# A change to a kernel

A Trainium2 kernel in raw Bass. Each change is traced through the code before it is run; then its result is given, and at the end why.

## The inputs

From the reference program:

~~~python
D_MODEL = 2048
BATCH = 1
SEQ = 256
DEPTH = 1
DEC_BATCH = 8
DEC_SEQ = 4
PAST_LEN = 2048
PAGE_SIZE = 128
N_HEADS = 16
N_KV_HEADS = 4
HEAD_DIM = 64
Q_GROUP = N_HEADS // N_KV_HEADS
ATTN_WIDTH = N_HEADS * HEAD_DIM
KV_WIDTH = N_KV_HEADS * HEAD_DIM
WINDOW = 128
ATTN_BLOCK = 128
ROPE_THETA = 10000.0
POOL_WINDOWS = (2, 4, 8, 16)
N_POOL_GROUPS = 4
POOL_WIDTH = D_MODEL // 2
POOL_GROUP = POOL_WIDTH // N_POOL_GROUPS
POOL_OUT_GROUP = D_MODEL // N_POOL_GROUPS
POOL_HIST = max(POOL_WINDOWS) - 1
IN_WIDTH = ATTN_WIDTH + 2 * KV_WIDTH + POOL_WIDTH + 2 * D_MODEL
PEER_HEADS = 8
N_KEYS = 128
N_EXPERTS = N_KEYS * N_KEYS
D_KEY = 256
HALF_KEY = D_KEY // 2
PEER_TOPK = 16
PEER_CHUNK = 128
ALPHA = (2.0 * DEPTH) ** 0.25
BETA = (8.0 * DEPTH) ** -0.25
LN_EPS = 1e-5
NEG_INF = -1e30
kernel_name = 'hybrid_pool_swa_peer_decode_step'
_drawn_inputs = setup_inputs
def setup_inputs(seed: int = 0) -> dict:
    key = jax.random.key(seed)
    ks = jax.random.split(key, 24)
    f32 = jnp.float32
    buf = min(WINDOW, PAST_LEN)
    nrm = lambda k, shape, scale: jax.random.normal(k, shape, f32) * scale
    return {
        'x_prompt': nrm(ks[0], (BATCH, SEQ, D_MODEL), 1.0),
        'x_sample': nrm(ks[1], (DEC_BATCH, DEC_SEQ, D_MODEL), 1.0),
        'cache_k': nrm(ks[2], (DEC_BATCH, buf, N_KV_HEADS, HEAD_DIM), 1.0),
        'cache_v': nrm(ks[3], (DEC_BATCH, buf, N_KV_HEADS, HEAD_DIM), 1.0),
        'state_pool': nrm(ks[4], (DEC_BATCH, POOL_HIST, POOL_WIDTH), 1.0),
        'w_in': nrm(ks[5], (D_MODEL, IN_WIDTH), D_MODEL ** -0.5),
        'b_in': nrm(ks[6], (IN_WIDTH,), 0.02),
        'attn_sinks': nrm(ks[7], (N_HEADS,), 0.5),
        'w_attn_br': nrm(ks[8], (ATTN_WIDTH, D_MODEL), ATTN_WIDTH ** -0.5),
        'w_pool': nrm(ks[9], (N_POOL_GROUPS, POOL_GROUP, POOL_OUT_GROUP), POOL_GROUP ** -0.5),
        'pool_scale': 1.0 + nrm(ks[10], (N_POOL_GROUPS, POOL_OUT_GROUP), 0.1),
        'w_out': nrm(ks[11], (D_MODEL, D_MODEL), BETA * D_MODEL ** -0.5),
        'ln1_g': 1.0 + nrm(ks[12], (D_MODEL,), 0.02),
        'ln1_b': nrm(ks[13], (D_MODEL,), 0.02),
        'w_query': nrm(ks[14], (D_MODEL, PEER_HEADS * D_KEY), D_MODEL ** -0.5),
        'sub_keys': nrm(ks[15], (PEER_HEADS, 2, N_KEYS, HALF_KEY), HALF_KEY ** -0.5),
        'peer_u': nrm(ks[16], (N_EXPERTS, D_MODEL), D_MODEL ** -0.5),
        'peer_v': nrm(ks[17], (N_EXPERTS, D_MODEL), BETA),
        'ln2_g': 1.0 + nrm(ks[18], (D_MODEL,), 0.02),
        'ln2_b': nrm(ks[19], (D_MODEL,), 0.02),
    }
def setup_inputs(seed=0):
    import zlib
    import numpy as np
    out = dict(_drawn_inputs(seed))
    spreads = {}
    factors = {'b_in': 2.763, 'attn_sinks': 8.0, 'ln2_g': 2.841, 'ln2_b': 2.912}
    for name, (base, spread) in spreads.items():
        noise = np.random.default_rng([zlib.crc32(name.encode()), seed]).standard_normal(out[name].shape)
        drawn = base * np.exp(spread * noise) if base else spread * noise
        out[name] = __import__('jax').numpy.asarray(drawn.astype(out[name].dtype))
    for name, factor in factors.items():
        out[name] = (out[name] * factor).astype(out[name].dtype)
    return out
~~~

## The kernel

This version passes the check below. Parts that the changes do not touch are left out, as marked.

~~~python
from contextlib import ExitStack
import numpy as np
import concourse.bass as bass
from concourse import mybir
F32 = mybir.dt.float32
F32R = mybir.dt.float32r
U32 = mybir.dt.uint32
ALU = mybir.AluOpType
ACT = mybir.ActivationFunctionType
AX_X = mybir.AxisListType.X
P = 128
D = 2048
# ... lines 13 to 15 left out
T = SEQ + NS
# ... lines 17 to 24 left out
PH, NK, HK, TOPK = 8, 128, 128, 16
# ... lines 26 to 29 left out
KT = D // P
HU = KT * P // 2
CH = 3
TC = T // CH
NHALF = 2 * PH
PHASES = {"u": (8, 1), "kv": (4, 1), "q": (8, 1), "gates": (32, 1), "pool": (2, 8), "attn": (8, 2),
          "out": (16, 1), "query": (16, 1), "peer_u": (128, 1), "peer_v": (128, 2)}
UNIT0, OUT0 = {}, {}
_u = _o = 0
for _name, (_n, _k) in PHASES.items():
    UNIT0[_name], OUT0[_name] = _u, _o
    _u += _n
    _o += _n * _k
UNITS = _u
BLOCKS = 16
ACT_EV0 = {"u": 0, "kv": 8, "q": 12, "gates": 20, "query": 52, "peer_u": 68}
DVE_EV0 = {"pool": 0, "attn": 16, "out": 32, "peer_v": 48}
NORM_EV0 = DVE_EV0["out"], DVE_EV0["peer_v"] + 16 * (BLOCKS - 1)
SAMPLE_UNITS = 8
HEAD_UNITS = (32 - SAMPLE_UNITS) // QG
# ... lines 50 to 59 left out
FIRST_UNITS = 4
PIECES = 8
W8 = KT * P // PIECES
ROT = (0, 1, 3, 4)
KEY_BANK = (2, 5)
TW = T + 8
# ... lines 66 to 102 left out
class Tally:
    def __init__(self, sem):
        self.sem, self.base, self.k = sem, 0, 0
    def inc(self, instruction):
        instruction.then_inc(self.sem, 1)
# ... lines 108 to 112 left out
    def stop(self, n):
        assert self.k == self.per, (self.k, self.per)
        self.base, self.k = 0, self.saved + n * self.per
def layer(nc, xT, w_in, w_pool, w_attn, w_out, w_query, keysT, peer_u, peer_v, vecs, consts,
# ... lines 117 to 119 left out
    with ctx:
        def sb(name, shape, dt=F32):
            return ctx.enter_context(nc.sbuf_tensor(name, shape, dt))
        def sem(name):
            return ctx.enter_context(nc.semaphore(name))
# ... lines 125 to 136 left out
        gb = sb("query_of_g_b", [P, 2, 2])
        with (nc.sbuf_tensor("g_stage", [P, 2, P, TG], F32) as gs,
              nc.sbuf_tensor("gate_T", [P, T], F32) as gT,
              nc.sbuf_tensor("gate_hi", [P, T], F32R) as gh,
              nc.sbuf_tensor("gate_lo", [P, T], F32R) as gl):
            pass
        bh = sb("b_hi", [P, KT, TW], F32R)
        bl = sb("b_lo", [P, KT, TW], F32R)
        head = 2 * 4 * T + 2 * 2 * 8 * T
# ... lines 146 to 151 stand in the diff
            assert off + n <= F.shape[1], (off, shape, F.shape)
            ap = F[:, off:off + n]
            names = "abcd"[:len(shape)]
            if len(shape) > 1:
                ap = ap.rearrange(f"p ({' '.join(names)}) -> p {' '.join(names)}",
                                  **dict(zip(names, shape)))
            return ap, off + n
        GG, o_front = carve(0, 32, T)
        RAW2, _ = carve(0, 2, KT * P)
        WH2, WL2 = (t.rearrange("p k t -> p (k t)")[:, 0:2 * KT * P].rearrange("p (u n) -> p u n", u=2)
                    for t in (bh, bl))
# ... lines 163 to 165 left out
        for _ in range(2):
# ... lines 167 to 180 left out
        RT[1], _ = carve(o_front + 8 * (16 + SEQ) + 8 * DB * 20, 4, T)
# ... lines 182 to 186 left out
        VS, o2 = carve(o2, KW)
        SX, o2 = carve(o2, 4, 8)
        QW, o2 = carve(o2, 2, QG, NS)
        PS, o = carve(o_front, 2, 4, P)
        QS, o = carve(o, 2, T)
        SP_, o = carve(o, 4, 2 * WIN)
# ... lines 193 to 202 stand in the diff
        CI, o = carve(o, CH, PH, TOPK)
        X1, o = carve(o, CH, PH, TOPK)
        X2, o = carve(o, CH, PH, TOPK)
        GA, o = carve(o, CH, PH, TOPK)
        I1, o = carve(o, CH, PH, TOPK)
        I2, o = carve(o, CH, PH, TOPK)
        CS1, o = carve(o, CH, PH, 1)
        SC, TV, TI, CV, CI, LS, X1, X2, GA, I1, I2, CS1 = (
            t[0:TC] for t in (SC, TV, TI, CV, CI, LS, X1, X2, GA, I1, I2, CS1))
        MEAN, o = carve(o, T)
        AB, o_ab = carve(o_st, 2, 8, T)
        GB, o_ab = carve(o_ab, 2, WITH, 8 * TG)
        assert o_ab == head
        I1T, o_ab = carve(max(o, o_ab + 6 * TOKS * P), T)
        I2T, o_ab = carve(o_ab, T)
        GS, o_ab = carve(o_ab, TOKS, P)
        ps = ctx.enter_context(nc.psum_tensor("ps", [P, 8, 512], F32))
        SB4 = ps[:, 2:6, :]
        TB = ps[:, 6, :]
        OB = ps[:, 7, :]
        SUM, SUMSQ = ps[:, 2, 0:T], ps[:, 5, 0:T]
        LNP = (OB[:, 0:T], ps[:, 2, 0:T])
        TMP, RSTD = ps[:, 5, 0:T], TB[:, 0:T]
        STAT = ps[0:TOK3, 3, 0:3], ps[0:TOK3, 4, 0:3]
        S3 = GG[0:TOK3, 29, 128:146].rearrange("p (n c) -> p n c", c=3)
        RP, RP1 = ps[0:TOK3, 4, 3:6], ps[0:TOK3, 4, 6:9]
# ... lines 229 to 233 left out
        def V(name):
            return vec[:, VEC[name][0]:VEC[name][1]]
        loaded = [sem(f"half_loaded_{n}") for n in range(4)]
        hi_ready, lo_ready = sem("hi_ready"), sem("lo_ready")
        outs_done = sem("outs_done")
        ev_act, ev_dve = sem("evicted_by_act"), sem("evicted_by_dve")
        x_loaded = [sem(f"x_loaded_{n}") for n in range(8)]
        w_loaded = [[sem(f"first_w_loaded_{q}_{u}") for u in range(FIRST_UNITS)] for q in range(PIECES)]
        w0_hi, w0_lo = sem("first_w_hi"), sem("first_w_lo")
        vec_in = sem("vec_in")
        x_hi, x_lo = sem("x_hi_ready"), sem("x_lo_ready")
        consts_in, caches_in, state_in, keys_in, x_again = (
            sem(n) for n in ("consts_in", "caches_in", "state_in", "keys_in", "x_again"))
        d_split, k_rope, q_rope = sem("pooled_split"), sem("k_rotated"), sem("q_rotated")
        q_side = sem("sample_q_side_by_side")
        dve = sem("dve_order")
        v_turned, v_copied = sem("v_turned"), sem("v_copied")
        sc_cache, sc_copied, sc_turned = sem("s_cache_scores"), sem("s_scores_copied"), sem("s_scores_turned")
        s_sm, s_exp, s_prob = sem("s_shifted"), sem("s_exp"), sem("s_probs")
        s_pt, s_ptc, s_pv, s_oh, s_ol = (sem(n) for n in (
            "s_probs_turned", "s_probs_copied", "s_pv", "s_o_hi", "s_o_lo"))
        h_q, h_scores, h_sm, h_exp, h_prob = (sem(n) for n in (
            "h_q_staged", "h_scores", "h_shifted", "h_exp", "h_probs"))
        h_pt, h_ptc, h_pv, h_oh, h_ol = (sem(n) for n in (
            "h_probs_turned", "h_probs_copied", "h_pv", "h_o_hi", "h_o_lo"))
        ln_pe, ln_dve, n_aff, n_hi, n_lo = (sem(n) for n in (
            "ln_pe", "ln_dve", "ln_scaled", "h_hi", "h_lo"))
        n_full, y_affine = sem("h_ready"), sem("y_affine_by_dve")
        ln_mean, ln_pcentred = sem("ln_mean"), sem("ln_centred_by_pool")
        ln_centred, ln_var, ln_sqrt, y_normed = (sem(n) for n in (
# ... lines 264 to 270 stand in the diff
        oh_ready, g_ev, g_stored = sem("onehots_ready"), sem("gates_evicted"), sem("gates_stored")
        a_stored = [sem("gelu_stored_0"), sem("gelu_stored_1")]
        blk_in = [sem("block_in_0"), sem("block_in_1")]
        act_ready, y_init = sem("gated_ready"), sem("y_init")
        stored, u_stored, kv_stored = sem("outputs_stored"), sem("u_stored"), sem("kv_stored")
        ones_set = sem("ones_set")
        u_rows, state_set = sem("u_rows_gathered"), sem("pool_state_set")
# ... lines 278 to 280 left out
        def bc(ap, axis, n):
            a = ap.unsqueeze(axis)
# ... lines 283 to 285 left out
        def block_piece(sp, b, s, n, i=None):
            if n < 2:
                dst, src = AB[:, s, 4 * n:4 * n + 4, :].rearrange("p e t -> p (e t)"), \
                    a_dram[bass.ds(2 * b + n, 1)].rearrange("a p n -> p (a n)")
            else:
                w = slice(0, 5) if n == 2 else slice(5, WITH)
                dst, src = GB[:, s, w, :], g_dram[bass.ds(b, 1), :, w, :].rearrange("a p w n -> p (a w) n")
# ... lines 293 to 297 left out
        def gate_bank(j, t):
            return ps[:, 2 + 2 * (j % 2) + t // 2, 256 * (t % 2):256 * (t % 2) + 256].rearrange(
# ... lines 300 to 304 left out
        def o_tiles(t, m, c):
            return t[:, 8:16, c * P:c * P + P].rearrange("p (a b) t -> p a b t", a=2)[
                :, :, bass.ds(m, 1), :].rearrange("p a b t -> p a (b t)")
# ... lines 308 to 312 left out
        def norm_first(ve, own, link, n, take, scale):
            marks, done = {}, NORM_EV0[n]
            def centre(e):
                ve.wait_ge(ev_dve, done + e + 1)
                ve.scalar_tensor_tensor(out=R[:, e, :], in0=TB[:, 0:T], scalar=-float(KT // 2), in1=R[:, e, :],
                                        op0=ALU.mult, op1=ALU.add).then_inc(shifted, 1)
            def centre_ahead(e):
                marks[e] = own.inc(ve.scalar_tensor_tensor(
                    out=R[:, e, :], in0=TB[:, 0:T], scalar=-float(KT // 2) / scale, in1=R[:, e, :],
                    op0=ALU.mult, op1=ALU.add))
            def add_sum(e):
# ... lines 324 to 330 left out
                else:
                    ve.tensor_tensor(SUMF, SUM, R[:, e, :], ALU.add).then_inc(ln_dve, 1)
            def add_square(e):
# ... lines 334 to 338 left out
                if e < KT - 2:
                    ve.tensor_tensor(SUMSQ, SUMSQ, SQ[:, e % 2], ALU.add).then_inc(sq_added, 1)
                else:
                    ve.tensor_tensor(SQF, SUMSQ, SQ[:, e % 2], ALU.add).then_inc(ln_dve, 1)
# ... lines 343 to 345 left out
                    ve.scalar_tensor_tensor(out=bl[:, e, 0:T], in0=R[:, e, :], scalar=V("g1")[:, e:e + 1],
                                            in1=bh[:, e, 0:T].bitcast(F32), op0=ALU.mult, op1=ALU.subtract)\
# ... lines 348 to 354 left out
            ve.tensor_tensor(FIRST, R[:, 0, :], R[:, 1, :], ALU.add).then_inc(ln_dve, 1)
# ... lines 356 to 371 left out
        def norm_tile(act, n, e):
# ... lines 373 to 376 left out
            if n == 0:
                act.activation(bh[:, e, 0:T], R[:, e, :], ACT.Copy, scale=V("g1")[:, e:e + 1]).then_inc(gr_hi, 1)
        def norm_stats(ve, link):
            ve.wait_ge(ln_pe, 2)
            ve.tensor_copy(MEAN, LNP[0]).then_inc(ln_mean, 1)
# ... lines 382 to 392 left out
        def norm_last(ve, link):
            by_pool = [2 * p + j for p in POOL_PAIRS for j in range(2)]
            own_tiles = [e for e in range(KT) if e not in by_pool]
            def affine(e):
                ve.wait_ge(n_aff, KT + e + 1)
                ve.tensor_scalar(R[:, e, :], R[:, e, :], V("g2")[:, e:e + 1], V("b2")[:, e:e + 1],
                                 ALU.mult, ALU.add).then_inc(y_affine, 1)
            def centre(e):
                ve.tensor_tensor(R[:, e, :], R[:, e, :], LNP[0], ALU.subtract).then_inc(ln_centred, 1)
# ... lines 402 to 415 left out
            ve.tensor_tensor(DIAG, bc(ident[0:TOK3, 0:TOK3], 1, 3), bc(RP1, 2, TOK3), ALU.mult).then_inc(ln_dve, 1)
# ... lines 417 to 419 left out
            for e in range(KT):
# ... lines 421 to 424 left out
                ve.tensor_tensor(R[:, e, :], R[:, e, :], RSTD, ALU.mult).then_inc(n_aff, 1)
# ... lines 426 to 429 left out
        def norm_pool(pool):
            pool.wait_ge(ln_mean, 2)
            for p in POOL_PAIRS:
                r = R[:, 2 * p:2 * p + 2, :]
                pool.tensor_tensor(r, r, bc(MEAN, 1, 2), ALU.subtract).then_inc(ln_pcentred, 1)
# ... lines 435 to 449 left out
        def last_sums(pe):
# ... lines 451 to 467 left out
            pe.matmul(RSTD, ONE, DIAG.rearrange("p c t -> p (c t)"), start=True, stop=True).then_inc(ln_pe, 1)
        def values(pe, c, probs):
            for g in range(KVH):
                r = slice(64 * (g % 2), 64 * (g % 2) + 64)
# ... lines 472 to 477 left out
        def _(sp):
# ... lines 479 to 483 left out
            def stream(src, u0, n, first=0):
                with sp.Fori(0, n // 2) as i:
                    for j in range(2):
                        load(src[first + 2 * i + j], u0, i, j)
            for q in range(PIECES):
                x, s = slice(2 * q, 2 * q + 2), slice(W8 * q, W8 * q + W8)
                sp.dma_start(R[:, x, :], xT[:, x, :]).then_inc(x_loaded[q], 16)
                for u in range(FIRST_UNITS):
                    sp.dma_start(first_w(u, raw, RAW2)[:, s], w_in[u, :, s]).then_inc(w_loaded[q][u], 16)
            sp.dma_start(vec[:, :], vecs).then_inc(vec_in, 16)
            for u in (4, 5):
                for h in range(2):
                    sp.wait_ge(w0_lo, FIRST_UNITS * (4 * h + 3) + u - 3)
# ... lines 497 to 500 left out
            stream(w_in, 6, 18, first=6)
# ... lines 502 to 504 left out
            sp.dma_start(KC, kcT).then_inc(caches_in, 16)
            sp.dma_start(VC, vc).then_inc(caches_in, 16)
            stream(w_in, 24, 28, first=24)
            for n in range(2):
                load(w_pool[n], UNIT0["pool"], 0, n)
            stream(w_attn, UNIT0["attn"], 8)
# ... lines 511 to 520 stand in the diff
            for n in range(2):
                sp.wait_ge(a_stored[n], 33)
            for j in range(8):
                load(peer_u[(BLOCKS - 1) * 8 + j], UNIT0["peer_u"] + (BLOCKS - 1) * 8, 0, j)
                block_piece(sp, j // 4, j // 4, j % 4)
            with sp.Fori(0, BLOCKS // 2 - 1) as i:
                for s in range(2):
                    for j in range(8):
                        load(peer_v[16 * i + 8 * s + j], UNIT0["peer_v"] + 8 * s, 8 * i, j)
                        if j < 4:
                            block_piece(sp, 2 * i + s + 2, s, j, i)
            stream(peer_v, UNIT0["peer_v"] + 112, 16, first=112)
# ... lines 533 to 540 left out
        def _(pool):
            def lower_half(j, h, mark):
                pool.wait_ge(hi_ready, mark)
                s = slice(h * HU, h * HU + HU)
                pool.tensor_tensor(wl[:, j, s], raw[:, j, s], wh[:, j, s].bitcast(F32),
                                   ALU.subtract).then_inc(lo_ready, 1)
            def lower(i, j):
                for h in range(2):
# ... lines 549 to 555 stand in the diff
        @block.scalar
        def _(act):
            def hi(phase, i, j):
                units, per = PHASES[phase]
                act.wait_ge(outs_done, OUT0[phase] + (i + j) * per + 1)
                k = (j + 1) % 2
                for h in range(2):
                    act.wait_ge(loaded[2 * k + h], 16 * ((UNIT0[phase] - FIRST_UNITS) // 2 + (j + 1) // 2 + 1) + i * 8)
                    s = slice(h * HU, h * HU + HU)
                    act.activation(wh[:, k, s], raw[:, k, s], ACT.Copy).then_inc(hi_ready, 1)
            def wait_out(phase, n):
                act.wait_ge(outs_done, OUT0[phase] + n + 2)
            def units(phase, n, first, body, step=2):
                with act.Fori(0, n // step) as i:
                    for j in range(step):
                        hi(phase, first + step * i, j)
                        body(first + step * i, j)
# ... lines 573 to 575 left out
            for q in range(PIECES):
                x, s = slice(2 * q, 2 * q + 2), slice(W8 * q, W8 * q + W8)
                act.wait_ge(x_loaded[q], 16)
                act.activation(ah[:, x, :], R[:, x, :], ACT.Copy).then_inc(x_hi, 1)
                for u in range(FIRST_UNITS):
                    act.wait_ge(w_loaded[q][u], 16)
                    act.activation(first_w(u, wh, WH2)[:, s], first_w(u, raw, RAW2)[:, s], ACT.Copy)\
                        .then_inc(w0_hi, 1)
            act.wait_ge(w0_hi, FIRST_UNITS * PIECES)
            act.sem_inc(hi_ready, 2 * FIRST_UNITS)
            act.wait_ge(vec_in, 16)
            def ev_u(i, j, bank=None):
                bank = j if bank is None else bank
                wait_out("u", i + j)
                bias = V("b_in")[:, bass.ds(i + j, 1)]
                act.activation(UP[:, bass.ds(i + j, 1), 16:16 + SEQ], ps[:, bank:bank + 1, 0:SEQ], ACT.Identity,
                               bias=bias)
                act.activation(US[:, bass.ds(i + j, 1), :, 16:20].rearrange("p a b s -> p (a b) s"),
                               ps[:, bank, SEQ:T].rearrange("p (b s) -> p b s", b=DB),
                               ACT.Identity, bias=bias).then_inc(ev_act, 1)
            act.wait_ge(outs_done, 2)
            for h in range(2):
                act.wait_ge(loaded[h], 16)
                s = slice(h * HU, h * HU + HU)
                act.activation(wh[:, 0, s], raw[:, 0, s], ACT.Copy).then_inc(hi_ready, 1)
# ... lines 601 to 607 stand in the diff
                .then_inc(u_rows, 1)
            act.activation(UOUT.rearrange("p (a s) -> p a s", a=8 * DB),
                           US[:, :, :, 16:20].rearrange("p a b s -> p (a b) s"), ACT.Copy).then_inc(u_rows, 1)
            act.wait_ge(x_lo, 8)
            def ev_kv(i, j):
                wait_out("kv", i + j)
                act.activation(R[:, bass.ds(8 + i + j, 1), :], ps[:, j:j + 1, 0:T], ACT.Identity,
                               bias=V("b_in")[:, bass.ds(8 + i + j, 1)]).then_inc(ev_act, 1)
            def ev_q(i, j):
                wait_out("q", i + j)
                act.activation(R[:, bass.ds(i + j, 1), :], ps[:, j:j + 1, 0:T], ACT.Identity,
                               bias=V("b_in")[:, bass.ds(12 + i + j, 1)]).then_inc(ev_act, 1)
            def ev_gate(i, j):
                wait_out("gates", i + j)
                act.activation(GG[:, bass.ds(i + j, 1), :], ps[:, j % 2:j % 2 + 1, 0:T], ACT.Sigmoid,
                               bias=V("b_in")[:, bass.ds(20 + i + j, 1)]).then_inc(ev_act, 1)
# ... lines 624 to 632 left out
            for j in range(SAMPLE_UNITS):
                if j == 0:
                    act.wait_ge(v_turned, 1)
                    act.wait_ge(d_split, PG)
                    act.activation(VN, TB.rearrange("p (a b) -> p a b", a=2), ACT.Copy).then_inc(v_copied, 1)
                    act.activation(VS[0:NS, :], OB[0:NS, 0:KW], ACT.Copy).then_inc(v_copied, 1)
                if j == 3:
                    act.wait_ge(sc_cache, 1)
                    act.activation(CS, ps[:, 2, :].rearrange("p (a b) -> p a b", a=4), ACT.Copy)\
# ... lines 642 to 646 left out
                if j == 6:
                    act.wait_ge(s_pt, 1)
                    act.activation(CS, TB.rearrange("p (a b) -> p a b", a=4), ACT.Copy).then_inc(s_ptc, 1)
                    act.activation(SM[0:NS, 0:2, :].rearrange("p a b -> p (a b)"),
                                   ps[0:NS, 2, :], ACT.Copy).then_inc(s_ptc, 1)
                hi("gates", 0, j)
                if j == 7:
                    act.wait_ge(s_pv, 1)
                    for odd in range(2):
                        act.activation(own_rows(bh, odd), own_cols(odd), ACT.Copy).then_inc(s_oh, 1)
                ev_gate(0, j)
            def attn_out(m, c):
                act.wait_ge(h_pv, 2 * m + c + 1)
                act.activation(o_tiles(bh, m, c), HO[c].rearrange("p (a b) -> p a b", a=2), ACT.Copy)\
                    .then_inc(h_oh, 1)
            with act.Fori(0, QG) as m:
                first = SAMPLE_UNITS + HEAD_UNITS * m
                for j in range(HEAD_UNITS):
# ... lines 665 to 671 left out
                    if j in (3, 4, 5):
# ... lines 673 to 675 left out
                        act.activation(dst, TB.rearrange("p (a b) -> p a b", a=4), ACT.Copy).then_inc(h_ptc, 1)
                    hi("gates", first, j)
                    if j == 5:
                        attn_out(m, 0)
                    ev_gate(first, j)
                attn_out(m, 1)
            act.dma_start(k_shift, k_nat[:, DS:, :]).then_inc(stored, 16)
            act.dma_start(v_shift, vc[DS:, :, :]).then_inc(stored, 16)
            act.dma_start(st_shift, st_nat[:, DS:, :]).then_inc(stored, 16)
            for j in range(2):
                hi("pool", 0, j)
            units("attn", 8, 0, lambda i, j: None)
            for l in range(KT):
# ... lines 689 to 700 stand in the diff
                    act.wait_ge(n_aff, e + 1)
                    act.activation(ah[:, e, :], R[:, e, :], ACT.Identity, scale=g, bias=b).then_inc(n_hi, 1)
                    act.wait_ge(n_hi, e + 1)
                    act.activation(R[:, e, :], R[:, e, :], ACT.Identity, scale=g, bias=b).then_inc(n_full, 1)
            for l in range(1, NHALF):
                hi("query", l - l % 2, l % 2)
                ev_query(l - 1)
            ev_query(NHALF - 1)
            def ev_peer(i, j):
# ... lines 710 to 712 left out
                act.activation(ST[:, j // 4, j % 4, :], ps[:, j % 2, 0:T], ACT.Gelu).then_inc(ev_act, 1)
            def store_half(i, half):
                act.wait_ge(ev_act, ACT_EV0["peer_u"] + 8 * i + 4 * half + 4)
                act.dma_start(a_dram[2 * i + half], ST[:, half, :, :].rearrange("p e t -> p (e t)"))\
                    .then_inc(a_stored[half], 16)
            def store_gates(w, n):
# ... lines 719 to 721 left out
                act.dma_start(g_dram[4 * n:4 * n + 4, :, bass.ds(w, 1), :].rearrange("b p w n -> p b (w n)"),
                              gs[:, bass.ds(w % 2, 1), 32 * n:32 * n + 32, :].rearrange(
# ... lines 724 to 733 left out
            with act.Fori(0, BEFORE - 1) as i:
# ... lines 735 to 737 left out
            with act.Fori(BEFORE - 1, BEFORE + 1) as i:
                peer_block(i)
            with act.Fori(1, WITH) as i:
                peer_block(BEFORE + i, i - 1)
            peer_block(BEFORE + WITH, WITH - 1)
            with act.Fori(BEFORE + WITH + 1, BLOCKS) as i:
                peer_block(i)
            with act.Fori(0, 60) as i:
# ... lines 746 to 756 left out
            act.activation(MEAN, LNP[0], ACT.Copy).then_inc(ln_mean, 1)
            act.wait_ge(ln_var, 2)
            act.activation(S3[:, 2], S3[:, 1], ACT.Sqrt).then_inc(ln_sqrt, 1)
            for e in range(AFFINE):
                act.wait_ge(n_aff, KT + e + 1)
                act.activation(R[:, e, :], R[:, e, :], ACT.Identity, scale=V("g2")[:, e:e + 1],
                               bias=V("b2")[:, e:e + 1]).then_inc(y_normed, 1)
        @block.vector
        def _(ve):
            own = Tally(dve)
            def link(instruction):
                ve.wait_ge(dve, own.inc(instruction))
# ... lines 769 to 773 left out
            for q in range(PIECES):
                x, s = slice(2 * q, 2 * q + 2), slice(W8 * q, W8 * q + W8)
                ve.wait_ge(x_hi, q + 1)
                ve.tensor_tensor(al[:, x, :], R[:, x, :], ah[:, x, :].bitcast(F32), ALU.subtract).then_inc(x_lo, 1)
                for u in range(FIRST_UNITS):
                    ve.wait_ge(w0_hi, FIRST_UNITS * q + u + 1)
                    ve.tensor_tensor(first_w(u, wl, WL2)[:, s], first_w(u, raw, RAW2)[:, s],
                                     first_w(u, wh, WH2)[:, s].bitcast(F32), ALU.subtract).then_inc(w0_lo, 1)
            ve.memset(UP[:, :, 0:16], 0.0).then_inc(state_set, 1)
            ve.wait_ge(state_in, 16)
            ve.tensor_copy(US[:, :, :, 0:16], SIN[:, :, 16:].rearrange("p a (b s) -> p a b s", b=DB))\
                .then_inc(state_set, 1)
# ... lines 786 to 793 stand in the diff
            for g in range(PG):
                t = slice(2 * g, 2 * g + 2)
                src = (UP[:, t], US[:, t])
                for level in range(g + 1):
                    step = 1 << level
                    lo = 2 * step
                    dst = PT[level % 2]
                    ve.tensor_tensor(dst[0][:, :, lo:], src[0][:, :, lo:], src[0][:, :, lo - step:-step], ALU.add)
                    link(ve.tensor_tensor(dst[1][:, :, :, lo:], src[1][:, :, :, lo:],
                                          src[1][:, :, :, lo - step:-step], ALU.add))
                    src = dst
                link(ve.tensor_tensor(src[0][:, :, 16:32], src[0][:, :, 16:32], bc(ratio[:, g, :], 1, 2), ALU.mult))
                w = 1.0 / (2 << g)
                ve.scalar_tensor_tensor(out=PD[:, :, 0:SEQ], in0=src[0][:, :, 16:], scalar=w,
                                        in1=UP[:, t, 16:], op0=ALU.mult, op1=ALU.subtract)
                for k in range(2):
                    last = ve.scalar_tensor_tensor(
                        out=PD[:, k, SEQ:T].rearrange("p (b s) -> p b s", b=DB), in0=src[1][:, k, :, 16:],
                        scalar=w, in1=US[:, 2 * g + k, :, 16:], op0=ALU.mult, op1=ALU.subtract)
                link(last)
                link(ve.tensor_copy(bh[:, t, 0:T], PD))
                ve.tensor_tensor(bl[:, t, 0:T], PD, bh[:, t, 0:T].bitcast(F32), ALU.subtract).then_inc(d_split, 1)
                ve.wait_ge(d_split, g + 1)
            angles = ps[:, 4, 0:T], ps[:, 5, 0:T]
            for bank, name in zip(angles, ("cos", "sin")):
                link(ve.tensor_copy(bank, C(name)))
            def rope(a, b, t0, t1, n, done):
                cos, sin = (bc(t, 1, n) for t in angles)
                ve.tensor_tensor(t0, b, sin, ALU.mult)
                link(ve.tensor_tensor(t1, a, sin, ALU.mult))
                ve.tensor_tensor(a, a, cos, ALU.mult)
                link(ve.tensor_tensor(b, b, cos, ALU.mult))
                ve.tensor_tensor(a, a, t0, ALU.subtract)
                last = ve.tensor_tensor(b, b, t1, ALU.add)
                last.then_inc(done, 1)
            ve.wait_ge(ev_act, 12)
# ... lines 830 to 832 left out
            for n in range(2):
                m = slice(2 * n, 2 * n + 2)
                ve.wait_ge(ev_act, ACT_EV0["q"] + 4 * n + 4)
                rope(qp[:, 0, m], qp[:, 1, m], RT[0][:, m], RT[1][:, m], 2, q_rope)
            def softmax(buf, n, sink, x, shifted):
                link(ve.tensor_reduce(SX[:, 0, x], buf[:, :, 0:n], AX_X, ALU.max))
                link(ve.tensor_tensor(SX[:, 0, x], SX[:, 0, x], sink, ALU.max))
                ve.tensor_tensor(SX[:, 1, x], sink, SX[:, 0, x], ALU.subtract).then_inc(shifted, 1)
                ve.tensor_tensor(buf[:, :, 0:n], buf[:, :, 0:n], bc(SX[:, 0, x], 2, n), ALU.subtract)\
                    .then_inc(shifted, 1)
            def divide(buf, n, x, exped, value, done):
                ve.wait_ge(exped, value)
                link(ve.tensor_reduce(SX[:, 2, x], buf[:, :, 0:n], AX_X, ALU.add))
                link(ve.tensor_tensor(SX[:, 2, x], SX[:, 2, x], SX[:, 1, x], ALU.add))
                link(ve.reciprocal(SX[:, 3, x], SX[:, 2, x]))
                ve.tensor_tensor(buf[:, :, 0:n], buf[:, :, 0:n], bc(SX[:, 3, x], 2, n), ALU.mult)\
# ... lines 849 to 878 left out
            for odd in range(2):
                ve.tensor_tensor(own_rows(bl, odd), own_cols(odd), own_rows(bh, odd).bitcast(F32), ALU.subtract)\
                    .then_inc(s_ol, 1)
            join_halves(QS, lambda r, half: R[r, half:half + 1, :]).then_inc(h_q, 1)
            with ve.Fori(0, QG) as m:
                own.start(m, 2 * 6)
                sink = V("sink")[:, bass.ds(4 * m, 4)]
                for c, n in ((0, WIN), (1, 2 * WIN)):
                    buf = SM if c == 0 else SP_
                    x = slice(4 * c, 4 * c + 4)
                    ve.wait_ge(h_scores, 2 * m + 3)
                    link(ve.scalar_tensor_tensor(
                        out=buf[:, :, 0:n], in0=SB4[:, :, 0:WIN] if c == 0 else SB4[:, :, WIN:3 * WIN],
                        scalar=SCALE, in1=bc(C("mask")[:, 2 * WIN - n:], 1, 4), op0=ALU.mult, op1=ALU.add))
                    softmax(buf, n, sink, x, h_sm)
                join_halves(QS, lambda r, half: R[r, bass.ds(2 * m + 2 + half, 1), :]).then_inc(h_q, 1)
                for c, n in ((0, WIN), (1, 2 * WIN)):
                    divide(SM if c == 0 else SP_, n, slice(4 * c, 4 * c + 4), h_exp, 4 * m + 2 * c + 2, h_prob)
                for c in range(2):
                    ve.wait_ge(h_oh, 2 * m + c + 1)
                    ve.tensor_tensor(o_tiles(bl, m, c), HO[c].rearrange("p (a b) -> p a b", a=2),
                                     o_tiles(bh, m, c).bitcast(F32), ALU.subtract).then_inc(h_ol, 1)
                own.stop(QG)
            for o in range(16):
                ve.wait_ge(outs_done, OUT0["pool"] + o + 2)
                ve.scalar_tensor_tensor(out=GG[:, o, :], in0=ps[:, ROT[o % 4], 0:T], scalar=V("scale")[:, o:o + 1],
                                        in1=GG[:, o, :], op0=ALU.mult, op1=ALU.mult).then_inc(ev_dve, 1)
            ve.wait_ge(ev_dve, 16)
            with ve.Fori(0, 4) as i:
                own.start(i, 4 * 3)
                for j in range(4):
                    o = 4 * i + j
                    ve.wait_ge(outs_done, OUT0["attn"] + o + 2)
                    m = ps[:, ROT[j]:ROT[j] + 1, 0:T]
                    link(ve.tensor_tensor(m, m, GG[:, bass.ds(16 + o, 1), :], ALU.mult))
                    link(ve.tensor_tensor(m, m, GG[:, bass.ds(o, 1), :], ALU.add))
                    link(ve.tensor_copy(ah[:, bass.ds(o, 1), :], m))
                    ve.tensor_tensor(al[:, bass.ds(o, 1), :], m, ah[:, bass.ds(o, 1), :].bitcast(F32),
                                     ALU.subtract).then_inc(ev_dve, 1)
                own.stop(4)
            ve.wait_ge(x_again, 16)
            def take_out(e):
                ve.wait_ge(outs_done, OUT0["out"] + e + 2)
                ve.scalar_tensor_tensor(out=R[:, e, :], in0=R[:, e, :], scalar=ALPHA, in1=ps[:, e % 2, 0:T],
                                        op0=ALU.mult, op1=ALU.add).then_inc(ev_dve, 1)
            ve.wait_ge(ev_dve, DVE_EV0["attn"] + KT)
            norm_first(ve, own, link, 0, take_out, ALPHA)
            norm_stats(ve, link)
            ve.sem_inc(sc_ev, 2)
            def key_scores_copy(l):
                ve.wait_ge(r_pe, l + 1)
                ve.tensor_copy(SC[:, :, l, :], ps[0:TC, KEY_BANK[l % 2], 0:CH * P].rearrange("p (c n) -> p c n", c=CH))\
                    .then_inc(sc_ev, 1)
# ... lines 932 to 943 stand in the diff
            def h_low(e):
                ve.wait_ge(n_full, e + 2)
                ve.tensor_tensor(al[:, e:e + 2, :], R[:, e:e + 2, :], ah[:, e:e + 2, :].bitcast(F32),
                                 ALU.subtract).then_inc(n_lo, 1)
            for l in range(NHALF):
                if l >= 2:
                    key_scores_copy(l - 2)
# ... lines 951 to 956 stand in the diff
                key_scores_copy(l)
            ve.wait_ge(n_lo, KT // 2)
            ve.tensor_scalar(R[:, :, :], R[:, :, :], ALPHA, None, ALU.mult).then_inc(y_init, 1)
            ve.wait_ge(sc_ev, NHALF + 2)
            def hold(mark):
                ve.wait_ge(dve, mark)
                ve.tensor_copy(tiny[:, 1:2], tiny[:, 0:1])
            def top16(lists):
                def stage(make):
                    for n, (scores, best, index) in enumerate(lists):
                        for c in range(CH):
# ... lines 968 to 975 left out
            for i in range(0, NHALF, 2):
                found = top16([(SC[:, :, l, :], TV[:, :, l, :], names[:, :, l, :]) for l in (i, i + 1)])
# ... lines 978 to 980 left out
            for h in range(0, PH, 2):
                for n in range(2):
                    a, b = (TV[:, :, 2 * (h + n) + half, :] for half in range(2))
                    for c in range(CH):
                        mark = own.inc(ve.tensor_tensor(LS[:, n, c, :].rearrange("p (a b) -> p a b", a=16),
                                                        bc(a[:, c], 2, 16), bc(b[:, c], 1, 16), ALU.add))
                hold(mark)
                found = top16([(LS[:, n], CV[:, :, h + n, :], chosen[:, :, h + n, :]) for n in range(2)])
# ... lines 989 to 991 left out
            ve.tensor_tensor(flat(CV), flat(CV), flat(CS1).broadcast_to([TC, CH * PH, TOPK]), ALU.subtract)\
# ... lines 993 to 998 left out
            iota16 = OB[0:TC, 0:TOPK]
            link(ve.tensor_copy(iota16, C("iota")[0:TC, 0:TOPK]))
            picked = SB4[0:TC].rearrange("p b n -> p (b n)").rearrange("p (m j) -> p m j", j=TOPK)
            for c in range(CH):
                for half, (x, out) in enumerate(((X1, I1), (X2, I2))):
                    e4 = picked.rearrange("p (h k) j -> p h k j", h=PH)
                    ks = bc(bc(iota16, 1, PH), 2, TOPK)
                    link(ve.tensor_tensor(e4, bc(x[:, c], 3, 16), ks, ALU.is_equal))
                    names = TI[:, c].rearrange("p (h s) j -> p s h j", s=2)[:, half]
                    link(ve.tensor_tensor(e4, e4, bc(names, 2, TOPK), ALU.mult))
                    link(ve.tensor_reduce(out[:, c].rearrange("p h k -> p (h k)"), picked, AX_X, ALU.add))
# ... lines 1010 to 1014 left out
            for n, dst in enumerate((I1T, I2T, gT[:, :])):
                ve.wait_ge(r_pe, NHALF + n + 1)
# ... lines 1017 to 1034 left out
            def gate_step(i, j, ahead):
                n = 8 * i + j
                ve.wait_ge(r_pe, NHALF + 3 + n + 1)
# ... lines 1038 to 1046 left out
                ve.tensor_tensor(to[:, :, :, TOKS * j:TOKS * j + TOKS].rearrange("p a e t -> p t (a e)"),
                                 both[:, :, 0, :], GS, ALU.add).then_inc(g_ev, 1)
# ... lines 1049 to 1060 left out
            def gate(s, e):
# ... lines 1062 to 1065 left out
                ve.tensor_tensor(bl[:, 8 * s + e, 0:T], AB[:, s, e, :], bh[:, 8 * s + e, 0:T].bitcast(F32),
                                 ALU.subtract).then_inc(act_ready, 1)
            def take(o, j, i):
                ve.wait_ge(outs_done, OUT0["peer_v"] + i + o + 2)
                ve.tensor_tensor(R[:, j, :], R[:, j, :], ps[:, ROT[(o + 2) % 4], 0:T], ALU.add).then_inc(ev_dve, 1)
# ... lines 1071 to 1090 left out
            def take_last(e):
                ve.wait_ge(outs_done, OUT0["peer_v"] + 16 * (BLOCKS - 1) + e + 2)
                ve.tensor_tensor(R[:, e, :], R[:, e, :], ps[:, ROT[(e + 2) % 4], 0:T], ALU.add).then_inc(ev_dve, 1)
# ... lines 1094 to 1098 left out
        def _(pe):
# ... lines 1100 to 1118 left out
            def unit(phase, evicted, ev0, i, j, mh, ml, m_wait=None):
                pe.wait_ge(evicted, ev0 + i + j - 1)
                product(j % 2, j % 2, FULL, mh, ml, UNIT0[phase] + i + j, m_wait)
# ... lines 1122 to 1131 left out
            def first_products(q, u, m, ready):
                pe.wait_ge(ready, q + 1)
                pe.wait_ge(w0_hi, FIRST_UNITS * q + u + 1)
# ... lines 1135 to 1137 left out
            def first_low(q, u):
                pe.wait_ge(w0_lo, FIRST_UNITS * q + u + 1)
# ... lines 1140 to 1155 left out
            for n in range(4):
                if n >= 2:
                    pe.wait_ge(ev_act, n + 3)
# ... lines 1159 to 1162 left out
            pe.wait_ge(ev_act, 12)
# ... lines 1164 to 1213 left out
            with pe.Fori(0, QG) as m:
                first = SAMPLE_UNITS + HEAD_UNITS * m
                for j in range(HEAD_UNITS):
# ... lines 1217 to 1240 left out
                    gate_unit(first, j)
# ... lines 1242 to 1246 left out
            pe.wait_ge(ev_act, ACT_EV0["gates"] + 32)
            for u in range(2):
                for o in range(8):
# ... lines 1250 to 1253 left out
                    product(ROT[n % 4], u, [(2 * o, 2 * g), (2 * o + 1, 2 * g + 1)], a_op(bh), a_op(bl),
                            UNIT0["pool"] + u)
            def pairs(phase, i, j, mh, ml, first=0):
                for o in range(2):
                    pe.wait_ge(ev_dve, DVE_EV0[phase] + 2 * i + 2 * j + o - 3)
                    product(ROT[(2 * j + o + first) % 4], j % 2, [(8 * o + k, k) for k in range(8)], mh, ml, UNIT0[phase] + i + j)
            pe.wait_ge(h_ol, 2 * QG + 1)
            with pe.Fori(0, 4) as i:
                for j in range(2):
                    pairs("attn", 2 * i, j, lambda k: bh[:, 8 + k, 0:T], lambda k: bl[:, 8 + k, 0:T])
# ... lines 1264 to 1270 left out
            with pe.Fori(2, 8) as i:
                for j in range(2):
                    out_unit(2 * i, j)
            def first_queries(j, ks):
                u = UNIT0["query"] + j
                for n, (w, m) in enumerate(((wh, bh), (wh, bl), (wl, bh))):
                    for k in ks:
                        if j == 0 and n < 2:
                            pe.wait_ge(gr_hi if n == 0 else gr_lo, k + 1)
                        if n != 1 and k % 8 == 0:
                            pe.wait_ge(hi_ready if n == 0 else lo_ready, 2 * u + k // 8 + 1)
                        last = pe.matmul(ps[:, ROT[j], 0:T + 2], w[:, j, k * P:k * P + P], m[:, k, 0:T + 2],
                                         start=(k == 0 and n == 0), stop=(k == KT - 1 and n == 2))
# ... lines 1284 to 1300 stand in the diff
            for j in range(2):
                pe.wait_ge(ev_dve, DVE_EV0["out"] + KT - 1 + j)
                first_queries(j, early)
                if j == 0:
# ... lines 1305 to 1311 stand in the diff
            with pe.Fori(1, 4) as i:
                for j in range(4):
                    q_unit(i, j)
                    key_scores(4 * i + j - 2, j % 2)
            pe.wait_ge(n_hi, KT)
            pe.wait_ge(n_lo, KT // 2)
            def u_unit(i, j, back=0):
                unit("peer_u", ev_act, ACT_EV0["peer_u"] - back, i, j, a_op(ah), a_op(al))
            for j in range(8):
                u_unit(0, j, back=2 if j < 2 else 0)
                if j < 2:
                    key_scores(NHALF - 2 + j, j)
            with pe.Fori(1, BEFORE - 1) as i:
                for j in range(8):
                    u_unit(8 * i, j)
            for j in range(8):
                if j == 6:
                    pe.wait_ge(r_idx, 1)
                    for src, dst in ((I1, ps[:, 4, :]), (I2, ps[:, 5, :]), (GA, ps[:, 6, :])):
                        for c in range(CH):
                            last = pe.transpose(dst[:, c * TC:c * TC + TC],
                                                src[:, c].rearrange("p h k -> p (h k)"), ident[0:TC, 0:TC])
                        last.then_inc(r_pe, 1)
                u_unit(8 * (BEFORE - 1), j)
            with pe.Fori(0, WITH) as i:
# ... lines 1337 to 1348 left out
            with pe.Fori(BEFORE + WITH, BLOCKS) as i:
# ... lines 1350 to 1352 left out
            def v_unit(i, s, j):
                if j == 1:
                    pe.wait_ge(ev_act, ACT_EV0["peer_u"] + 128)
                pairs("peer_v", 16 * i + 8 * s, j,
                      lambda k: bh[:, 8 * s + k, 0:T], lambda k: bl[:, 8 * s + k, 0:T], first=2)
            with pe.Fori(0, BLOCKS // 2 - 1) as i:
# ... lines 1359 to 1363 left out
            with pe.Fori(0, 4) as n:
# ... lines 1365 to 1397 left out
        np.repeat(attn_sinks.reshape(KVH, QG).T, NS, axis=0),
        ln1_g.reshape(KT, P).T, ln1_b.reshape(KT, P).T, ln2_g.reshape(KT, P).T, ln2_b.reshape(KT, P).T], axis=1)
# ... lines 1400 to 1436 left out
~~~

## The check

Each version is built for the chip and then run in the instruction-level simulator with its race detector on. The run must end, and the outputs must be finite and agree with the reference within bounds. A version can fail by a data race, a semaphore race, a deadlock, NaN or inf, wrong values, a read of memory that it has not written, or a refusal by the build. The simulator fills memory that was never written with NaN and refuses most reads of bytes that still belong to an earlier tile. The race detector takes semaphore waits and drains, with what follows from them, as order. Queue order serves between TensorE's matmuls and transposes, except in the row-tile case below; on another engine it does not order a compute instruction's write after an earlier compute instruction's read, whatever the distance. It also counts as data races, when nothing orders them, two engines on one PSUM bank and 32-partition quadrant, reads included; two matmuls from different row tiles of one tiling mode into one bank and quadrant; and two Pool instructions in which different Q7 cores both read or both write the same 16 partitions, the cores being counted from each operand's start partition. A wait on an engine's compute instruction covers its earlier compute instructions. Most reads of SBUF or PSUM bytes last written under another tensor's name are refused, padding included.

## Change 1, to the kernel above

~~~diff
--- before.py
+++ after.py
@@ -146,6 +146,15 @@
         with (nc.sbuf_tensor("arena_head", [P, head], F32),
               nc.sbuf_tensor("onehots", [P, 2, 3, TOKS, P], F32R) as OH):
             pass
+        q_at = 2 * 4 * T + T
+        k_at = 2 * 4 * T + 2 * T + CH * NHALF * P
+        with (nc.sbuf_tensor("arena_to_queries", [P, q_at], F32),
+              nc.sbuf_tensor("query_hi", [P, 2, T], F32R) as QH,
+              nc.sbuf_tensor("query_lo", [P, 2, T], F32R) as QL,
+              nc.sbuf_tensor("arena_to_keys", [P, k_at - q_at - 4 * T], F32),
+              nc.sbuf_tensor("keys_hi", [P, NHALF, P], F32R) as SKH,
+              nc.sbuf_tensor("keys_lo", [P, NHALF, P], F32R) as SKL):
+            pass
         F = sb("F", [P, (212863 - 4 * (6 * KT * P + 3 * KT * T + 2 * KT * TW + VECS + CONSTS + P)) // 4 - 64])
         def carve(off, *shape):
             n = int(np.prod(shape))
@@ -193,10 +202,12 @@
         SQ = GG[:, 26:28, :]
         SUMF, SQF, FIRST, VAR, RS0 = (GG[:, n, :] for n in (22, 23, 24, 25, 28))
         ST, o_st = carve(0, 2, 4, T)
-        QT, o = carve(o_st, 2, T)
-        LS, _ = carve(o, 2, CH, TOPK * TOPK)
-        SC, o = carve(o, CH, NHALF, P)
-        SK, _ = carve(o, NHALF, P)
+        QT, o_q = carve(o_st, T)
+        assert o_q == q_at
+        LS, _ = carve(o_st + 2 * T, 2, CH, TOPK * TOPK)
+        SC, o = carve(o_st + 2 * T, CH, NHALF, P)
+        SK, _ = carve(o - NHALF * P, NHALF, P)
+        assert o == k_at
         TV, o = carve(o, CH, NHALF, TOPK)
         TI, o = carve(o, CH, NHALF, TOPK)
         CV, o = carve(o, CH, PH, TOPK)
@@ -264,7 +275,8 @@
             "ln_centred", "ln_variance", "ln_sqrt", "y_normed"))
         shifted, squared, sq_added = sem("r_shifted"), sem("r_squared"), sem("square_added")
         gr_hi, gr_lo, gb_hi, gb_lo = (sem(n) for n in ("gr_hi", "gr_lo", "g_b_hi", "g_b_lo"))
-        q_normed = sem("query_normed")
+        q_normed, q_low = sem("query_normed"), sem("query_low")
+        sk_hi, sk_lo = sem("keys_hi"), sem("keys_lo")
         sc_ev = sem("key_scores_copied")
         r_pe, r_exp_in, r_exp, r_idx = (sem(n) for n in (
             "route_pe", "route_shifted", "route_exp", "route_choices"))
@@ -511,10 +523,10 @@
             sp.wait_ge(h_pv, 2 * QG)
             sp.wait_ge(kv_stored, 32)
             sp.dma_start(R[:, :, :], xT).then_inc(x_again, 16)
-            stream(w_out, UNIT0["out"], 8)
+            stream(w_out, UNIT0["out"], 4)
             sp.wait_ge(ev_dve, DVE_EV0["attn"] + KT)
             sp.dma_start(SK, keysT).then_inc(keys_in, 16)
-            stream(w_out, UNIT0["out"] + 8, 8, first=8)
+            stream(w_out, UNIT0["out"] + 4, 12, first=4)
             stream(w_query, UNIT0["query"], 16)
             stream(peer_u, UNIT0["peer_u"], (BLOCKS - 1) * 8)
             sp.wait_ge(g_stored, 64 * WITH + 65)
@@ -549,7 +561,16 @@
                     lower_half(j, h, 4 * i + 2 * j + h + 1)
             pool.wait_ge(w0_lo, FIRST_UNITS * PIECES)
             pool.sem_inc(lo_ready, 2 * FIRST_UNITS)
-            with pool.Fori(FIRST_UNITS // 2, UNITS // 2) as i:
+            keys_at = UNIT0["out"] // 2 + 4
+            with pool.Fori(FIRST_UNITS // 2, keys_at) as i:
+                for j in range(2):
+                    lower(i, j)
+            for n in range(2):
+                lower(keys_at, n)
+                pool.wait_ge(sk_hi, n + 1)
+                k = slice(n * NHALF // 2, (n + 1) * NHALF // 2)
+                pool.tensor_tensor(SKL[:, k, :], SK[:, k, :], SKH[:, k, :].bitcast(F32), ALU.subtract).then_inc(sk_lo, 1)
+            with pool.Fori(keys_at + 1, UNITS // 2) as i:
                 for j in range(2):
                     lower(i, j)
             norm_pool(pool)
@@ -601,7 +622,7 @@
             for u in range(FIRST_UNITS):
                 ev_u(u, 0, bank=u)
             units("u", 4, 4, lambda i, j: ev_u(i, j, bank=FIRST_UNITS + j))
-            act.activation(bh[:, :, T:T + 1], V("g1").unsqueeze(2), ACT.Copy).then_inc(gb_hi, 1)
+            act.activation(bh[:, :, T:T + 1], V("g1").unsqueeze(2), ACT.Copy, scale=-1.0).then_inc(gb_hi, 1)
             act.activation(bh[:, :, T + 1:T + 2], V("b1").unsqueeze(2), ACT.Copy).then_inc(gb_hi, 1)
             act.wait_ge(ev_act, 8)
             act.activation(HOUT.rearrange("p (a s) -> p a s", a=8), UP[:, :, 16 + SEQ - HIST:], ACT.Copy)\
@@ -689,12 +710,16 @@
                 hi("out", l - l % 2, l % 2)
                 for e in {4: (0, 1), 5: (2, 3), 6: (4, 5)}.get(l, (l - 1,) if l > 6 else ()):
                     norm_tile(act, 0, e)
+                if l in (5, 6):
+                    act.wait_ge(keys_in, 16)
+                    k = slice((l - 5) * NHALF // 2, (l - 4) * NHALF // 2)
+                    act.activation(SKH[:, k, :], SK[:, k, :], ACT.Copy).then_inc(sk_hi, 1)
             hi("query", 0, 0)
             norm_tile(act, 0, KT - 1)
             norm_act(act)
             def ev_query(l):
                 act.wait_ge(q_normed, l + 1)
-                act.activation(QT[:, l % 2, :], QT[:, l % 2, :], ACT.Identity, scale=-1.0,
+                act.activation(QH[:, l % 2, :], ps[:, ROT[l % 4], 0:T], ACT.Identity,
                                bias=gb[:, l % 2, 1:2]).then_inc(ev_act, 1)
                 for e in h_pair(l):
                     g, b = V("g1")[:, e:e + 1], V("b1")[:, e:e + 1]
@@ -786,8 +811,9 @@
             ve.wait_ge(ev_act, 8)
             for n, name in enumerate(("g1", "b1")):
                 ve.wait_ge(gb_hi, n + 1)
-                ve.tensor_tensor(bl[:, :, T + n:T + n + 1], V(name).unsqueeze(2),
-                                 bh[:, :, T + n:T + n + 1].bitcast(F32), ALU.subtract).then_inc(gb_lo, 1)
+                ve.scalar_tensor_tensor(out=bl[:, :, T + n:T + n + 1], in0=V(name).unsqueeze(2), scalar=(-1.0, 1.0)[n],
+                                        in1=bh[:, :, T + n:T + n + 1].bitcast(F32), op0=ALU.mult, op1=ALU.subtract)\
+                    .then_inc(gb_lo, 1)
             ve.wait_ge(consts_in, 16)
             ve.wait_ge(state_set, 2)
             ratio = C("ratio").rearrange("p (g s) -> p g s", g=PG)
@@ -932,12 +958,15 @@
             def ev_query(l):
                 a = ps[:, ROT[l % 4], :]
                 ve.wait_ge(outs_done, OUT0["query"] + l + 2)
-                if l >= 2:
-                    ve.wait_ge(ev_act, ACT_EV0["query"] + l - 1)
                 link(ve.tensor_copy(gb[:, l % 2, :], a[:, T:T + 2]))
-                link(ve.scalar_tensor_tensor(out=QT[:, l % 2, :], in0=MEAN, scalar=gb[:, l % 2, 0:1],
-                                             in1=a[:, 0:T], op0=ALU.mult, op1=ALU.subtract))
-                ve.tensor_tensor(QT[:, l % 2, :], QT[:, l % 2, :], RSTD, ALU.mult).then_inc(q_normed, 1)
+                link(ve.scalar_tensor_tensor(out=QT, in0=MEAN, scalar=gb[:, l % 2, 0:1],
+                                             in1=a[:, 0:T], op0=ALU.mult, op1=ALU.add))
+                ve.tensor_tensor(a[:, 0:T], QT, RSTD, ALU.mult).then_inc(q_normed, 1)
+            def low_query(l):
+                ve.wait_ge(ev_act, ACT_EV0["query"] + l + 1)
+                ve.scalar_tensor_tensor(out=QL[:, l % 2, :], in0=ps[:, ROT[l % 4], 0:T], scalar=gb[:, l % 2, 1:2],
+                                        in1=QH[:, l % 2, :].bitcast(F32), op0=ALU.add, op1=ALU.subtract)\
+                    .then_inc(q_low, 1)
             def h_tile(e):
                 link(ve.tensor_tensor(R[:, e, :], R[:, e, :], LNP[0], ALU.subtract))
                 ve.tensor_tensor(R[:, e, :], R[:, e, :], RSTD, ALU.mult).then_inc(n_aff, 1)
@@ -951,6 +980,7 @@
                 ev_query(l)
                 for e in h_pair(l):
                     h_tile(e)
+                low_query(l)
                 for e in h_pair(l - 1)[0:1]:
                     h_low(e)
             for l in range(NHALF - 2, NHALF):
@@ -1284,17 +1314,20 @@
                 return last
             def q_unit(i, j):
                 l = 4 * i + j
-                pe.wait_ge(ev_act, ACT_EV0["query"] + l - 3)
+                if not isinstance(i, int) or i:
+                    pe.wait_ge(q_low, l - 3)
                 product(ROT[j], j % 2, FULL, lambda k: bh[:, k, 0:T + 2], lambda k: bl[:, k, 0:T + 2],
                         UNIT0["query"] + l, cols=T + 2)
             def key_scores(l, j):
-                pe.wait_ge(ev_act, ACT_EV0["query"] + l + 1)
+                pe.wait_ge(q_low, l + 1)
                 pe.wait_ge(sc_ev, l + 1)
-                rhs = SK[:, bass.ds(l, 1), :] if not isinstance(l, int) else SK[:, l:l + 1, :]
+                kh, kl = (t[:, l:l + 1, :] if isinstance(l, int) else t[:, bass.ds(l, 1), :] for t in (SKH, SKL))
                 b = KEY_BANK[j]
                 for c in range(CH):
-                    last = pe.matmul(ps[0:TC, b:b + 1, c * P:c * P + P], QT[:, j, c * TC:c * TC + TC], rhs,
-                                     start=True, stop=True)
+                    out, t = ps[0:TC, b:b + 1, c * P:c * P + P], slice(c * TC, c * TC + TC)
+                    pe.matmul(out, QH[:, j, t], kh, start=True, stop=False)
+                    pe.matmul(out, QL[:, j, t], kh, start=False, stop=False)
+                    last = pe.matmul(out, QH[:, j, t], kl, start=False, stop=True)
                 last.then_inc(r_pe, 1)
             early, late = range(KT - 2), range(KT - 2, KT)
             pe.wait_ge(gb_lo, 2)
@@ -1305,7 +1338,7 @@
                     norm_sums(pe)
             for j in range(2):
                 first_queries(j, late).then_inc(outs_done, 1)
-            pe.wait_ge(keys_in, 16)
+            pe.wait_ge(sk_lo, 2)
             for j in range(2):
                 q_unit(0, 2 + j)
                 key_scores(j, j)
~~~

### Trace

1. Hunks in order.
   - Placeholders put `QH`, `QL`, `SKH`, `SKL` at fixed places in the arena.
   - `QT` shrinks to one T, `LS` and `SC` keep `o_st + 2 * T`, and `SK` moves to `o - NHALF * P`.
   - New semaphores are `q_low`, `sk_hi`, `sk_lo`.
   - SP issues the `SK` load after 4 `w_out` units instead of 8.
   - Pool splits its unit loop and makes `SKL` in two halves.
   - ACT negates the g1 column in `bh`, makes `SKH` at l = 5 and 6, and writes `QH` from PSUM.
   - DVE negates the g1 residue, normalises in PSUM, and makes `QL`.
   - PE waits on `q_low` and `sk_lo`, and runs three matmuls per score chunk.

2. Sign of the query. `bh` column T holds hi(-g1), and `bl` is `V*(-1) - bh`, the residue of -g1. Column T+1 keeps `scalar=1.0`, the residue of b1. Then `gb[...,0]` = -Wg, and `MEAN*gb + a` = a - mean*Wg. Times RSTD plus `gb[...,1]` is the query, so dropping `scale=-1.0` on ACT is consistent. `QL` is (ps + bias) - QH, the correct residue. Values close here.

3. Operand legality. `scalar_tensor_tensor` for `QT` has `MEAN` in SBUF and `a` in PSUM. The RSTD multiply has `QT` in SBUF and RSTD in PSUM. `low_query` has one PSUM tensor, with `QH` in SBUF. Each has at most one PSUM tensor input, as the Trainium skill's PSUM page requires on VectorE. Pool's subtraction uses only SBUF. Legal.

4. Query bank reuse. `q_unit(1,0)`, l = 4, rewrites bank ROT[0] after `q_low >= 1`, that is after `low_query(0)` has read it. For l = 15 the wait is 12, covering `low_query(11)`, again the former user of that bank. ACT's read at l is before `low_query(l)` through `ev_act`. For i = 0 the wait is gone, and l = 2 and 3 use banks 3 and 4; their earlier users lie partly in lines left out. This question does not decide the verdict.

5. Accumulation in the key banks. Each c starts with `start=True` and finishes its three matmuls before the next c starts, so the skill's rule about clearing a bank's bits harms no open group.

6. Layout with numbers. SEQ = 256 and NS = 8*4 = 32, so T = 288. `o_st` = 2*4*288 = 2304. `QT` is floats 2304..2592 and `q_at` = 2592. `QH` is 2592..3168 and `QL` 3168..3744. `SC` starts at 2304 + 576 = 2880 and has 3*16*128 = 6144 floats, ending at 9024 = `k_at`. `SKH` is 9024..11072 and `SKL` 11072..13120. `SK` is 9024 - 2048 = 6976 up to 9024. Both asserts hold, but neither tests overlap between `SC` and the query operands.

7. Does `SC` lie on `QH`? `SC[:, 0, l, :]` is 2880 + 128l. `QH[:, 1, :]` is 2880..3168, so it shares bytes with l = 0, 1 and part of 2. `QL` 3168..3744 shares bytes with l = 2 to 6. The partitions overlap on 0 to 95.
   - At DVE l = 1, `low_query(1)` reads `QH[:, 1]`. At l = 2, `key_scores_copy(0)` runs first: it waits `r_pe >= 1` and writes 2880..3008.
   - PE's first score increment rests on `q_low >= 1`, which covers `low_query(0)` only. The `n_full` wait in `h_low` first comes at l = 3, after copy 0, so it does not order that write after the read either. On DVE, queue order does not order that write after the earlier read.
   - PE's `key_scores(1)` reads `QH[:, 1]` with `q_low >= 2` and `sc_ev >= 2`. `ve.sem_inc(sc_ev, 2)` already meets the latter, so nothing orders the read against copy 0.
   - Later, l = 3 on ACT rewrites `QH[:, 1]` over the scores of half 0. The overlap therefore also destroys results, and a read by PE under `query_hi` after the copy would meet bytes last written through `F`.
   This is an unordered pair on every schedule.

8. Moved `SK` against what else lies in 6976..9024. `GG` is `carve(0, 32, T)`, floats 0..9216. Tile n starts at 288n. `FIRST` = GG 24 is 6912..7200, `VAR` 25 is 7200..7488, `SQ` 26 and 27 are 7488..8064, `RS0` 28 is 8064..8352, and S3 lies in tile 29. `SK` covers most of `FIRST` and all of the rest. Of `GG`, the old place, from 9024, met only the end of tile 31, whose last printed reader is the attention stage.

9. Is the key load ordered with the norm scratch? SP waits `ev_dve >= DVE_EV0["attn"] + KT`, the end of attention, and issues `sp.dma_start(SK, keysT)`. DVE waits for the same count, calls `norm_first`, and issues `ve.tensor_tensor(FIRST, R[:, 0, :], R[:, 1, :], ALU.add)`. Its visible waits concern the takes and its own order; none is on `keys_in`. Only ACT waits `keys_in`, at l = 5 and 6. `FIRST` needs outputs 0 and 1 only, while ACT reaches l = 5 after that stage's start. So the DMA's write of 6976..9024 and the DVE write at 6976..7200 have no printed edge either way.

10. Could a left-out `norm_first` line order them? Its printed dependence is `take_out`, `ev_dve`, `squared`, `ln_dve`. The squares also go to `SQ` (7488..8064) while ACT reads `SK` in two halves for `SKH` and Pool reads `SK` for `SKL` at `keys_at`. Pool's reads are followed by `sk_lo`, on which only PE waits, after the early query products. The square buffer is written for tiles long before then, so the squares cannot be waiting on `sk_lo` through PE's query scores. The conflict with Pool's read remains on the printed lines, and it comes ahead of the `SC` conflict in time.

11. Remaining places. PE's wait `sk_lo >= 2` covers both halves of both key tensors, because Pool waits `sk_hi` first. Pool's two halves follow `lower(keys_at, n)`, units 8 and 9 of the out phase. ACT's `SKH` at l = 5 and 6 precedes its `hi` for l = 8 and 9, so no wait cycle appears. `SKH` meets GG 31 only after attention.

12. Weighing. The key load and the norm scratch share bytes with no edge between them, and shortly afterwards `SC` shares bytes with `QH` and `QL` with no edge on the same engine or from PE. Both are unordered accesses by the detector's rule. Wrong values and a refused read under another name would follow from the same overlaps, but later or depending on timing. The forecast is a data race, first around the keys and the norm scratch.

Verdict before the run: it fails with a data race (chance of passing: 3 in 100).

### Result

The version failed with a data race.

~~~text
RaceCondition: Single-core race (core 0)
WRITE(F) without proper synchronization with prior op WRITE(F) that updates keys_in to 16, but this WRITE only waited on keys_in >= 0. The prior op is SDMA packets on HWDGE queue of SP (qSPDynamicHW) engines 0,1,2,3,4,5,6,7,8,9,10,11,12,13,14,15 (#170 on engine 0).
Prior Instruction I-304 :  SP DMACopy wait:S[evicted_by_dve]>=32 out=[dt.float32@F_set+6976:[[15975, 128], [1, 2048]]] in=[dt.float32@in_keysT_set:[[2048, 128], [1, 2048]]] queue=qSPDynamicHW mode=Copy oob_is_err=True cce_op=AluOpType.bypass single_packet=False ant_dge_precooked=True  update:S[keys_in]+=16
Current Instruction I-3271 : DVE TensorTensor wait:S[evicted_by_dve]>=34 out=[dt.float32@F_set+6912:[[15975, 128], [1, 288]]] in=[dt.float32@R_set:[[4608, 128], [1, 288]], dt.float32@R_set+288:[[4608, 128], [1, 288]]] op=AluOpType.add  update:S[ln_dve]++1
~~~

## Trying a fix

Step 9 found it: I-304 loads `SK` at F+6976, I-3271 writes `FIRST` at F+6912, with no `keys_in` wait. `SK` needs bytes outside the norm scratch: 2880..4928. Step 7's slip is mended too: `QH` and `QL` take 1152..2304, clear of `SC`, until `ST` tiles 4 to 7 replace them.

~~~diff
--- before.py
+++ after.py
@@ -147,5 +147,5 @@
               nc.sbuf_tensor("onehots", [P, 2, 3, TOKS, P], F32R) as OH):
             pass
-        q_at = 2 * 4 * T + T
+        q_at = 4 * T
         k_at = 2 * 4 * T + 2 * T + CH * NHALF * P
         with (nc.sbuf_tensor("arena_to_queries", [P, q_at], F32),
@@ -203,9 +203,9 @@
         SUMF, SQF, FIRST, VAR, RS0 = (GG[:, n, :] for n in (22, 23, 24, 25, 28))
         ST, o_st = carve(0, 2, 4, T)
-        QT, o_q = carve(o_st, T)
-        assert o_q == q_at
+        QT, _ = carve(o_st, T)
+        assert o_st == q_at + 4 * T
         LS, _ = carve(o_st + 2 * T, 2, CH, TOPK * TOPK)
         SC, o = carve(o_st + 2 * T, CH, NHALF, P)
-        SK, _ = carve(o - NHALF * P, NHALF, P)
+        SK, _ = carve(o_st + 2 * T, NHALF, P)
         assert o == k_at
         TV, o = carve(o, CH, NHALF, TOPK)
~~~

`SK` now meets only idle gate tiles 10 to 17, and `SC` replaces it after `sk_lo`. `QH` and `QL` end at 2304; `ST` tile 4 is written after peer unit 4, which PE issues behind `key_scores(15)`. `SKH` stays at 9024 and the total is unchanged. The risks are the left-out place of `DIAG` and an output store still reading under `SKL`. Both look less likely than a clean run. Chance of passing: 77 in 100.

The patched version passed the check.

The run confirms that no access in the simulator conflicts with the new places; the patched version was not run on a chip. It cures the fault: the key load now lies outside the norm scratch, with no wait added. No part of the change is given up. The fears about `DIAG` and an output store under `SKL` were guesses at left-out lines. The move of `QH` and `QL` was not tested alone.

## Why change 1 failed

The deciding rule comes from the Trainium skill's DMA page: only the full completion count shows that a DMA's data has landed. Before the change `SK` began at 9024, above the norm scratch whose places are printed, so the load shared no bytes with it. On a chip, the write that landed second could corrupt the keys, or `FIRST` if it was not yet read, and the later squares would also land inside `SK` (not run).

The trace in hindsight. Steps 8 and 9 decided it, and both hold. The result settles step 10's doubt whether a left-out line orders the two writes: none does. Its remarks on when squares are written rest on left-out lines, as does the open question in step 4 about banks 3 and 4. Step 7's second fault, `SC` over `QH` and `QL`, is in the printed code, but the failing run stopped before reaching it. The patched version does not have it.

To carry over. When a DMA target in a shared arena is moved, compute its new float range against every scratch alias live between the DMA's issue and its last reader. Then check that each overlapping access is ordered either before the DMA's issue or after the last reader of its data; a wait on the DMA's semaphore alone would order the two writes and still let the scratch overwrite the data before it is read.
